# A change to a kernel

A Trainium2 kernel in raw Bass. Each change is traced through the code before it is run; then its result is given, and at the end why.

## The inputs

From the reference program:

~~~python
D_MODEL = 1024
BATCH = 1
SEQ = 512
DEPTH = 2
D_MIX = D_MODEL
D_CONV = D_MIX // 4
D_LRU = D_MIX // 4
D_ATTN = D_MIX // 2
CONV_KERNEL = 31
LRU_HEADS = 4
LRU_HEAD_DIM = D_LRU // LRU_HEADS
LRU_CONV = 4
LRU_C = 8.0
HEAD_DIM = 64
N_Q_HEADS = D_ATTN // HEAD_DIM
N_KV_HEADS = 2
GQA_REP = N_Q_HEADS // N_KV_HEADS
KV_DIM = N_KV_HEADS * HEAD_DIM
WINDOW = 128
BLOCK = 128
REL_BUCKETS = 32
REL_MAX_DIST = 128
D_FF = 2816
ALPHA = (2.0 * DEPTH) ** 0.25
BETA = (8.0 * DEPTH) ** -0.25
LN_EPS = 1e-5
D_IN = 2 * D_CONV + 2 * D_LRU + D_ATTN + 2 * KV_DIM
DEPTH_2 = 1
CTX_LEN = 256
GRID_W = 64
CHUNK = 128
ROWS_PER_CHUNK = CHUNK // GRID_W
EPS = 1e-6
SSD_HEAD_DIM = 64
SSD_HEADS = D_MODEL // SSD_HEAD_DIM
SSD_WIDTH = SSD_HEADS * SSD_HEAD_DIM
SSD_GROUPS = 4
SSD_STATE = 128
SSD_CONV = 3
DT_MIN = 0.001
DT_MAX = 0.1
GN = SSD_GROUPS * SSD_STATE
N_XBC = SSD_WIDTH + 2 * GN
N_SCAN = N_XBC + 2 * SSD_HEADS
MLP_WIDTH = D_MODEL
MLP_GROUP_DIM = 128
N_EXPERTS = 16
def setup_inputs(seed=0):
    out = dict(first_inputs(seed))
    for name, value in second_inputs(seed + 1).items():
        if name != "x":
            out[name + "_2"] = value
    return out
def setup_inputs(seed=0):
    import zlib
    import numpy as np
    out = dict(_drawn_inputs(seed))
    spreads = {}
    factors = {'lru_bx': 8.0, 'attn_sinks': 6.59, 'c_ctx_2': 2.76, 'd_skip_2': 8.0}
    for name, (base, spread) in spreads.items():
        noise = np.random.default_rng([zlib.crc32(name.encode()), seed]).standard_normal(out[name].shape)
        drawn = base * np.exp(spread * noise) if base else spread * noise
        out[name] = __import__('jax').numpy.asarray(drawn.astype(out[name].dtype))
    for name, factor in factors.items():
        out[name] = (out[name] * factor).astype(out[name].dtype)
    return out
~~~

## The kernel

This version passes the check below. Parts that the changes do not touch are left out, as marked.

~~~python
import concourse.bass as bass
from concourse import mybir
from contextlib import ExitStack
import numpy as np
def first_block_program(nc, d, mem):
    f32 = mybir.dt.float32
    ALU, ACT, AX = mybir.AluOpType, mybir.ActivationFunctionType, mybir.AxisListType
    ALPHA = (2.0 * 2) ** 0.25
    L, KT, FT, T = 2, 8, 22, 512
    HEADS, WIN = 8, 128
    SLOTS, HT, HK = 4, T // 2, FT // 2
    ctx = ExitStack()
    with ctx:
        arena, psum, scratch = mem["arena"], mem["psum"], mem["scratch"]
        cursor = [0]
        def place(*shape):
            size = int(np.prod(shape))
# ... lines 18 to 25 left out
        def sem(name):
            return mem["sem"](name)
        xT = place(KT, T)
# ... lines 29 to 47 left out
        band = place(HEADS, 2 * WIN)
        acc = place(T)
# ... lines 50 to 59 left out
        hid_at = cursor[0]
# ... lines 61 to 79 left out
        rows = prob[0].rearrange("p a b -> p (a b)")[:, 0:768].rearrange("p (a b) -> p a b", b=128)
# ... lines 81 to 87 left out
        x_sum = r_flat.rearrange("p (c k h t) -> p c k h t", c=2, k=4, h=2)
# ... lines 89 to 92 left out
        oblocks = [arena[:, hid_at + 5 * HT * i:hid_at + 5 * HT * (i + 1)].rearrange("p (b t) -> p b t", t=HT)
# ... lines 94 to 98 left out
        def bank(b):
            return psum[:, b, :]
# ... lines 101 to 109 left out
        def words(at, *shape):
            size = int(np.prod(shape))
            v = arena[:, at:at + size]
            if len(shape) == 2:
                return v.rearrange("p (a b) -> p a b", b=shape[1])
            if len(shape) == 3:
                return v.rearrange("p (a b c) -> p a b c", b=shape[1], c=shape[2])
            return v
# ... lines 118 to 130 stand in the diff
            return (4, 2) if i % 2 else (0, 2)
        def four_slots(i):
            lo = 2 if i % 2 else 0
            return snaps[:, lo:lo + 4, :].rearrange("p s (i t) -> p s i t", t=128)
        def raw_of(at, i):
            slot = (at + 2 * i) % SLOTS
            base = ring_at + slot * 2048
# ... lines 138 to 145 stand in the diff
            return cur[:, c:c + 1]
        x_in, rows_in, more_rows, oh_in, sink_in, e_out, band_in = map(sem, (
            "x_in", "rows_in", "more_rows", "oh_in", "sink_in", "e_out", "band_in"))
        consts, x_tr, par_tr, par_ok, e_mm, e_ok, y_exp, y_in, lam_ok = map(sem, (
            "consts", "x_tr", "par_tr", "par_ok", "e_mm", "e_ok", "y_exp", "y_in", "lam_ok"))
        ada_in, ada_mm, ada_out, ada_rows_in, ada_tr, silu_ok, par2_ok = map(sem, (
            "ada_in", "ada_mm", "ada_out", "ada_rows_in", "ada_tr", "silu_ok", "par2_ok"))
# ... lines 153 to 158 stand in the diff
        cur_ready = sem("cur_ready")
        finer_ready, prod_done, snap_done, mult_done = map(sem, ("finer_ready", "prod_done", "snap_done", "mult_done"))
        acc_ready, centre_done, diff_ready, sq_ready, delta_done, delta_sq, var_done, small_var, std_ready = map(
            sem, ("acc_ready", "centre_done", "diff_ready", "sq_ready", "delta_done", "delta_sq",
                  "var_done", "small_var", "std_ready"))
        rstd_small, rstd_done, norm_ready = map(sem, ("rstd_small", "rstd_done", "norm_ready"))
        gw_ready, gw_used, xc_ready, gate_mm, gates_ready, decay_ready, m2_ready, mult_ready = map(
            sem, ("gw_ready", "gw_used", "xc_ready", "gate_mm", "gates_ready", "decay_ready",
                  "m2_ready", "mult_ready"))
        lru_ready = sem("lru_ready")
        half_done, acc2_ready, x_lo, tail_done = sem("half_done"), sem("acc2_ready"), sem("x_lo"), sem("tail_done")
        h_diff, h_delta, h_dsq, h_var, h_small, h_std, h_rstd, h_spread, h_norm = map(sem, (
            "h_diff", "h_delta", "h_dsq", "h_var", "h_small", "h_std", "h_rstd", "h_spread", "h_norm"))
        out_sums, y_sums, out_first, out_free, out_res = map(
            sem, ("out_sums", "y_sums", "out_first", "out_free", "out_res"))
        conv_ready, cmean_done, cdiff, csq, cvar_done, cstd, cnorm, y_act, y_dve = map(sem, (
            "conv_ready", "cmean_done", "cdiff", "csq", "cvar_done", "cstd", "cnorm", "y_act",
            "y_dve"))
        s_done, s_used, max_ready, exp_ready, prob_ready, tr_done, pt_ready, o_done, o_used = map(
            sem, ("s_done", "s_used", "max_ready", "exp_ready", "prob_ready", "tr_done",
                  "pt_ready", "o_done", "o_used"))
        UP, OUT, PAIRS, BF = HK, 14, 3, 7
        PARTS = ((0, 3), (3, 3), (6, 3), (9, 2))
        DOWN = 4 * len(PARTS)
        FFN_U, MIX_U = 2 * UP + DOWN, OUT + 1 + PAIRS + 2
        LAYER_U = 2 * FFN_U + MIX_U
        def ffn_at(f):
            return f // 2 * LAYER_U + f % 2 * (FFN_U + MIX_U)
# ... lines 187 to 199 left out
        def landed(g):
            return 16 * sum(loads_of(h) for h in range(g % SLOTS, g + 1, SLOTS))
# ... lines 202 to 211 left out
        def set_at(f, m):
            return 4 * ((m + (f == 2)) % 2)
# ... lines 214 to 224 left out
        def _(sp):
# ... lines 226 to 248 left out
            def ffn_loads(f):
                l, s, at = f // 2, f % 2, ffn_at(f)
# ... lines 251 to 258 left out
                with sp.Fori(1, UP // 2) as i:
                    for p in range(2):
                        pair(i * 2 + p, i * 4 + (at + 2 * p), at + 2 * p, True)
                pair(UP - 1, at + 2 * UP - 2, at + 2 * UP - 2, True)
                for u in range(DOWN):
                    g = at + 2 * UP + u
                    q, (k0, n) = u // 4, PARTS[u % 4]
# ... lines 266 to 272 left out
                    if u == 2:
                        ada_load(6 * f)
                    if u >= 4 and u % 2 == 0:
                        a = 6 * f + (u - 4) // 2
# ... lines 277 to 283 stand in the diff
                      .then_inc(band_in, 16)
            for l in range(L):
                ffn_loads(2 * l)
                if l:
# ... lines 288 to 334 left out
        def _(pool):
# ... lines 336 to 353 left out
            for l in range(1, L):
# ... lines 355 to 359 left out
                for name in ("conv_dw_b", "conv_ln_g", "conv_ln_b", "lru_conv_w", "lru_conv_b",
# ... lines 361 to 364 left out
                    pool.dma_start(rows[at:at + n, 2 * l, :], src).then_inc(more_rows, 16)
# ... lines 366 to 369 left out
            for name, n in (("c_2", 8), ("c_ctx_2", 8), ("ada_b_2", 48), ("norm1_w_2", 8), ("norm2_w_2", 8),
                            ("conv_b_2", 16), ("ssd_norm_w_2", 8), ("final_norm_w_2", 8)):
                v = d[name] if len(d[name].shape) == 1 else d[name][0]
                pool.dma_start(rows[at:at + n, 4, :], v.rearrange("(k p) -> k p", p=128)).then_inc(more_rows, 16)
# ... lines 374 to 376 left out
            def sum_tiles(l, n):
# ... lines 378 to 389 left out
                if n == 1:
# ... lines 391 to 393 left out
                    pool.tensor_tensor(acc, rT[:, 4, :], rT[:, 5, :], ALU.add).then_inc(acc2_ready, 1)
# ... lines 395 to 412 left out
        def _(pe):
            pe.sem_inc(set_free[0], 1)
# ... lines 415 to 443 left out
            def norm_stats(n):
# ... lines 445 to 457 left out
                pe.matmul(bank(at + 1), onesD, rT[:, 7, :], start=False, stop=True).then_inc(delta_done, 1)
# ... lines 459 to 512 left out
            def up_raw(f, m, k0, k1):
# ... lines 514 to 516 left out
                if k0 == 0:
                    pe.wait_ge(w_ready[slot], landed(g))
                    pe.wait_ge(set_free[m], f * 8 + 1)
# ... lines 520 to 526 left out
            def first_halves(l, h, j0, j1):
                for side in range(2):
                    g = mix_at(l) + side
                    if h == 0 and j0 == 0:
                        pe.wait_ge(w_ready[g % SLOTS], landed(g))
# ... lines 532 to 560 left out
            def up_rest(f, m, slot):
                b0 = set_at(f, m)
                wv, sv = w_blocks(slot, 4), w_sums(m, 4)
                pe.wait_ge(sums_ready, f * FFN_U + m + 1)
# ... lines 565 to 576 left out
            def ada_chunk(f, j):
# ... lines 578 to 582 left out
                pe.wait_ge(set_free[(q + 1) % 2], f * 8 + 7 + (q + 1) // 2)
# ... lines 584 to 588 left out
            def ada_columns():
                pe.wait_ge(ada_rows_in, 64 * 24)
                for h in range(2):
                    for g in range(4):
                        mm = pe.matmul(psum[:, set_at(3, 0) + 1, 48 * h:48 * h + 48],
# ... lines 594 to 597 left out
            def products(b0, wv, sv, k, right, first, last, sums_of=None, only=None):
# ... lines 599 to 602 left out
                for i, (b, c, w, x) in enumerate(left):
# ... lines 604 to 607 left out
                    mm = pe.matmul(psum[:, b0 + b, c:c + HT], w, right(x), start=(first and c == 0),
                                   stop=last, skip_group_check=True)
                return mm
            def fine_product(b0, w, extra, x, fine, first):
                w = w.rearrange("p f (d k c) -> p f d k c", d=2, c=128)
                extra = extra.rearrange("p s (k c) -> p s k c", c=128)
                for n in range(7):
                    for k in range(2):
                        left, right = ((w[:, 0, 1, k, :], x(2 + k, 0)), (extra[:, 1, k, :], fine[:, 2, k, :]),
                                       (w[:, 1, 1, k, :], fine[:, 3, k, :]), (extra[:, 0, k, :], fine[:, 0, k, :]),
                                       (w[:, 0, 0, k, :], x(k, 0)), (w[:, 1, 0, k, :], fine[:, 1, k, :]),
                                       (extra[:, 2, k, :], x(2 + k, 1)))[n]
# ... lines 620 to 667 stand in the diff
                for k in range(4):
                    if k_waits:
                        pe.wait_ge(x_ready, (0, 16, 24, 40)[f] + 2 * k + 2)
                    right = {B11: xT[:, k, 0:HT], B21: xT[:, k + 4, 0:HT], B22: xT[:, k + 4, HT:],
                             T1: x_sum[:, 0, k, 0, :], T3: x_sum[:, 0, k, 1, :],
                             T2: x_sum[:, 1, k, 0, :], T4: x_sum[:, 1, k, 1, :]}
# ... lines 674 to 677 left out
            def ffn(f):
                at = ffn_at(f)
                for m in range(2):
                    if f:
                        up_rest(f, m, (at + m) % SLOTS)
                        continue
# ... lines 684 to 690 stand in the diff
                    q, (k0, n) = u // 4, PARTS[u % 4]
                    pe.wait_ge(sums_ready, f * FFN_U + 2 * UP + u + 1)
                    if u % 4 == 0:
                        pe.wait_ge(set_free[q % 2], f * 8 + 7 + q // 2)
# ... lines 695 to 708 left out
                    for only in ((True, False) if q == 0 else (None,)):
                        if only is False:
                            pe.wait_ge(hid_ready, f * 4 + u + 1)
                        for k in range(n):
                            mm = products(set_at(f, q % 2), wv, sv, k, lambda b: hid[:, b, k0 + k, :],
# ... lines 714 to 743 left out
            def scores(l, n):
# ... lines 745 to 750 left out
                first = 0 if n else WIN
# ... lines 752 to 790 left out
            def mixer(l):
                def value_tile(t):
                    g = mix_at(l) + 11
                    if t == 0:
                        pe.wait_ge(w_ready[g % SLOTS], landed(g))
# ... lines 796 to 802 left out
                def unit(n, j0=0, j1=KT):
                    side, g = n % 2, mix_at(l) + n
                    if j0 == 0:
                        pe.wait_ge(w_ready[g % SLOTS], landed(g))
# ... lines 807 to 832 left out
                def out_first_part():
                    g = pair_at(l, 0)
                    pe.wait_ge(w_ready[g % SLOTS], landed(g))
# ... lines 836 to 861 left out
                def out_half(i, h):
                    g = tile_at(l, i)
                    if h == 0:
                        pe.wait_ge(w_ready[g % SLOTS], landed(g))
# ... lines 866 to 938 left out
        def _(act):
# ... lines 940 to 943 left out
            for l in range(1):
# ... lines 945 to 949 left out
                for name in ("conv_dw_b", "conv_ln_g", "conv_ln_b", "lru_conv_w", "lru_conv_b",
# ... lines 951 to 954 left out
                    act.dma_start(rows[at:at + n, 2 * l, :], src).then_inc(rows_in, 16)
# ... lines 956 to 960 left out
            for j, k in enumerate(NORM_ORDER):
                act.wait_ge(x_tr, j + 1)
                act.copy(xT[:, k, :], bank(6 + j % 2)).then_inc(x_ready, 1)
# ... lines 964 to 974 left out
            def norm(n, g):
                act.wait_ge(diff_ready, n * 4 + 4)
                for k in (6, 7):
                    act.activation(xT[:, k, :], rT[:, k, :], ACT.Square).then_inc(sq_ready, 1)
# ... lines 979 to 987 left out
            def half_norm(n, g):
                def squares(h):
# ... lines 990 to 993 left out
                    act.activation(xT[:, 6:8, half(h)], rT[:, 6:8, half(h)], ACT.Square).then_inc(sq_ready, 1)
# ... lines 995 to 1026 left out
            def ffn(f):
                at = ffn_at(f)
                def first_product(to, g, b0):
                    act.wait_ge(unit_done, g + 1)
                    act.copy(to, psum[:, b0, 0:HT]).then_inc(first_ready, 1)
                def snapshot(to, b0):
                    act.copy(snaps[:, to, :], psum[:, b0:b0 + 2, :].rearrange("p b c -> p (b c)")[:, 0:896])\
                       .then_inc(snap_done, 1)
                def silu(i):
                    if i:
                        act.wait_ge(set_free[(i + 1) % 2], f * 8 + 3 + (i - 1) // 2)
                    else:
                        act.wait_ge(set_free[0], f * 8 + 2)
                    gate, _ = gate_up(i)
                    both = snaps[:, gate:gate + 2, 0:T]
                    act.activation(both, both, ACT.Silu).then_inc(silu_done, 1)
# ... lines 1043 to 1067 stand in the diff
                        act.wait_ge(e_ok, 1)
                        act.dma_start(scratch[h:h + 1], erow[h:h + 1, :].unsqueeze(1).to_broadcast([1, 128, 3 * WIN]))\
                           .then_inc(e_out, 16)
                silu(UP - 1)
                n = f // 2 * 3 + f % 2 * 2
                act.activation(junk, eps_ln, ACT.Sqrt)
                for q in range(4):
                    if q == 3:
                        early_squares(n)
                    else:
                        for j in (2 * q, 2 * q + 1):
                            a, b = 6 * f + j, set_at(f, (q + 1) % 2) + j % 2
# ... lines 1080 to 1082 left out
                            act.copy(ada_part, psum[:, b, 0:256]).then_inc(ada_out, 1)
                    first_product(blocks[q % 2][:, 4, :], at + 2 * UP + 4 * q + 3, set_at(f, q % 2))
# ... lines 1085 to 1088 left out
            def exps(l, n):
                act.wait_ge(max_ready, l * 4 + n + 1)
                first = 0 if n else WIN
                for h in range(HEADS):
                    p = prob[n][:, h, first:]
# ... lines 1094 to 1096 left out
            def copies(l, n):
                for r in range(4):
                    act.wait_ge(tr_done, l * 16 + n * 4 + r + 1)
                    first = 0 if n else 1
# ... lines 1101 to 1107 left out
            def mixer(l):
                def put(n):
# ... lines 1110 to 1123 left out
                    act.activation(out, bank(mix_bank(l, n)), func, scale=scale).then_inc(bank_free[n % 2], 1)
# ... lines 1125 to 1146 left out
                act.activation(conv_rstd, bank(3), ACT.Sqrt, bias=eps_conv).then_inc(cstd, 1)
# ... lines 1148 to 1166 left out
                for p in range(PAIRS):
                    act.wait_ge(unit_done, pair_at(l, p) + 1)
                    act.copy(oblocks[p % 2][:, 4, :], psum[:, pair_set(p), 0:HT]).then_inc(out_first, 1)
# ... lines 1170 to 1178 left out
        def _(dve):
# ... lines 1180 to 1188 left out
            def early_diffs(n):
# ... lines 1190 to 1192 left out
                for p in range(2 if n % 3 == 1 else 3):
                    two = rT[:, 2 * p:2 * p + 2, :]
                    dve.tensor_tensor(two, two, centre, ALU.subtract).then_inc(diff_ready, 1)
# ... lines 1196 to 1199 left out
            def norm(n, f):
# ... lines 1201 to 1212 left out
                dve.tensor_tensor(vstd, psum[:, NORM_AT[n] + 2, 0:128], dsq, ALU.subtract).then_inc(small_var, 1)
# ... lines 1214 to 1234 left out
            def half_norm(n):
                f = n // 3 * 2 + n % 3 // 2
                out, b0 = blocks[1], set_at(f, 1)
                def lo_pair():
# ... lines 1239 to 1247 left out
                    dve.scalar_tensor_tensor(out=rT[:, 6:8, 0:HT], in0=out[:, 0:3:2, :], scalar=0.5 / ALPHA,
                                             in1=xT[:, 6:8, 0:HT], op0=ALU.mult, op1=ALU.add).then_inc(h_diff, 1)
# ... lines 1250 to 1253 left out
                def hi_second():
                    dve.wait_ge(tail_done, f * 2 + 2)
                    dve.tensor_tensor(out[:, 1, :], out[:, 1, :], psum[:, b0 + 1, 0:HT], ALU.add)\
                       .then_inc(set_free[1], 1)
                    dve.drain()
                    dve.scalar_tensor_tensor(out=rT[:, 6:8, HT:], in0=out[:, 1:4:2, :], scalar=0.5 / ALPHA,
                                             in1=xT[:, 6:8, HT:], op0=ALU.mult, op1=ALU.add).then_inc(diff_ready, 1)
# ... lines 1261 to 1268 left out
                def minus_delta(h, k):
                    dve.wait_ge(h_delta, n * 4 + 2 * h + 2)
                    both = rT[:, k:k + 5:4, half(h)]
# ... lines 1272 to 1345 left out
            def sums(side, slot, n, loaded, done, wv=None, ready=sums_ready):
                dve.wait_ge(w_ready[slot], loaded)
                if done is not None:
                    dve.wait_ge(unit_done, done)
                wv, sv = w_blocks(slot, n) if wv is None else wv, w_sums(side, n)
                a11, a12, a21, a22 = wv[:, 0, :, 0, :], wv[:, 1, :, 0, :], wv[:, 0, :, 1, :], wv[:, 1, :, 1, :]
                dve.tensor_tensor(sv[:, 0, :, :], a21, a22, ALU.add)
                dve.tensor_tensor(a21, a11, a21, ALU.subtract)
                dve.drain()
                dve.tensor_tensor(sv[:, 1, :, :], sv[:, 0, :, :], a11, ALU.subtract)
                dve.drain()
                dve.tensor_tensor(sv[:, 2, :, :], a12, sv[:, 1, :, :], ALU.subtract).then_inc(ready, 1)
# ... lines 1358 to 1360 left out
            def collect(m, ready, b0):
                dve.wait_ge(first_ready, ready)
                collect_into(blocks[m], b0).then_inc(set_free[m], 1)
# ... lines 1364 to 1374 left out
            def collect_first(f, m):
                b0 = set_at(f, m)
                ps = psum[:, b0:b0 + 4, :].rearrange("p b (h t) -> p (b h) t", h=2)
                base = snaps_at + 2 * m * 896
                def two(at, step):
                    return arena[:, base + at:base + at + 2 * step].rearrange("p (a b) -> p a b", b=step)[:, :, 0:HT]
                def one(at):
                    return words(base + at, HT)
# ... lines 1383 to 1385 left out
                dve.tensor_tensor(two(0, T), twice(T), ps[:, 1:3, :], ALU.add)
                dve.drain()
                dve.tensor_tensor(two(896, HT), twice(T), ps[:, 4:6, :], ALU.add)
                dve.drain()
# ... lines 1390 to 1396 stand in the diff
                    x = x4.rearrange("p (d k) (q c) -> p d k q c", d=2, q=2)
                    low = x4[:, 0:2, :].rearrange("p k (q c) -> p q k c", q=2)
                    dve.tensor_tensor(out[:, 0:2], x[:, :, :, 1, :], low, ALU.subtract)
# ... lines 1400 to 1406 stand in the diff
                    dve.wait_ge(w_ready[(at + 2 * i + m) % SLOTS], landed(at + 2 * i + m))
                dve.tensor_tensor(s1, raw[:, 1, 0], raw[:, 1, 1], ALU.add)
                return dve.tensor_tensor(raw[:, 1, 0], raw[:, 0, 0], raw[:, 1, 0], ALU.subtract)
            def coarse_second(at, i):
                raw, _ = raw_of(at, i)
                dve.tensor_tensor(s2, s1, raw[:, 0, 0], ALU.subtract)
            def coarse_third(at, i):
                raw, _ = raw_of(at, i)
                dve.tensor_tensor(s4_of(i), raw[:, 0, 1], s2, ALU.subtract)
            def fine_sums(at, i, which):
                _, base = raw_of(at, i)
                first, step = (base, ada_slot_at + 512 - base) if which == 0 else (base + 2048, 512)
                def of(f2, d2):
                    at = first + f2 * 1024 + d2 * 256
                    return arena[:, at:at + 2 * step].rearrange("p (m s) -> p m s", s=step)[:, :, 0:256]
                a11, a12, a21, a22 = of(0, 0), of(0, 1), of(1, 0), of(1, 1)
                more = w_extra[:, 2 * which:2 * which + 2, :, :]
                dve.tensor_tensor(more[:, :, 0, :], a21, a22, ALU.add)
                dve.tensor_tensor(a21, a11, a21, ALU.subtract)
                dve.drain()
# ... lines 1427 to 1439 stand in the diff
                dve.drain()
                dve.tensor_tensor(v[:, :, 1, :], v[:, :, 4, :], v[:, :, 6, :], ALU.add)
# ... lines 1442 to 1449 stand in the diff
                dve.drain()
                ins = [snaps[:, s:s + 2, 0:T].rearrange("p h (f t) -> p h f t", f=2) for s in (gate, up)]
                dve.tensor_tensor(hid[:, B11:B11 + 4, i, :].rearrange("p (f h) t -> p h f t", f=2), ins[0], ins[1],
                                  ALU.mult).then_inc(mult_done, 1)
            def ffn(f):
                at = ffn_at(f)
                def hid_sums(part):
                    k0, n = PARTS[part]
                    def of(b, count=1, step=1):
                        return hid[:, b:b + (count - 1) * step + 1:step, k0:k0 + n, :]
                    dve.tensor_tensor(of(T1, 2, 2), of(T3, 2, 2), of(B11, 2), ALU.subtract)
                    dve.drain()
                    dve.tensor_tensor(of(T2), of(B22), of(T1), ALU.subtract)
                    dve.drain()
                    dve.tensor_tensor(of(T4), of(B21), of(T2), ALU.subtract).then_inc(hid_ready, 1)
                finer_x(0)
                coarse_first(at, 1).then_inc(finer_ready, 1)
# ... lines 1467 to 1472 left out
                fine_sums(at, 1, 0)
                finer_x(1)
                finer_x(2)
# ... lines 1476 to 1501 stand in the diff
                hid_sums(0)
                sums(1, n % SLOTS, PARTS[1][1], landed(n), at + 2 * UP)
                hid_sums(1)
                unfold(f, UP - 1)
                n = f // 2 * 3 + f % 2 * 2
                for u in range(DOWN):
                    g, q = at + 2 * UP + u, u // 4
                    if f < 3 and u == 12:
                        dve.drain()
                    if u + 2 < DOWN:
                        sums(side_of(f, u + 2), (g + 2) % SLOTS, PARTS[(u + 2) % 4][1], landed(g + 2), g + 1)
                    elif f == 1 and u + 2 == DOWN:
                        first_sums(f + 1, 0)
                    if u == 0:
                        dve.drain()
                        hid_sums(2)
                        gated(f, UP - 1)
# ... lines 1519 to 1523 left out
                    if u == 14 and f == 3:
                        put_modulation(set_at(f, 0) + 1)
                    if u % 4 == 3 and (f == 3 or q < 3):
                        collect(q % 2, f * 6 + 2 + q + 1, set_at(f, q % 2))
# ... lines 1528 to 1539 left out
            def scores(l, n):
                b, first = n % 2, 0 if n else WIN
# ... lines 1542 to 1544 left out
                dve.tensor_tensor(p, ps[:, :, first:], band[:, :, first:], ALU.add).then_inc(s_used, 1)
# ... lines 1546 to 1550 left out
                dve.tensor_tensor(esink[:, b, :], sink_of[0], mx[:, b, :], ALU.subtract)
                dve.tensor_scalar(nmx[:, b, :], mx[:, b, :], -1.0, None, ALU.mult).then_inc(max_ready, 1)
            def normalise(l, n):
                b, first = n % 2, 0 if n else WIN
                p = prob[n][:, :, first:]
# ... lines 1556 to 1560 left out
                dve.tensor_tensor(p, p, rsum[:, b, :].unsqueeze(2).to_broadcast([128, HEADS, 256 - first]),
                                  ALU.mult).then_inc(prob_ready, 1)
            def taps(out, pad, n, w, bias, first=0, end=None, tiles=(0, 1)):
                for c in range(first, n if end is None else end):
# ... lines 1565 to 1573 left out
                    if c < n - 1:
                        dve.drain()
                return last
            sink_of = [None]
# ... lines 1578 to 1584 stand in the diff
                    if t == 0:
                        dve.memset(cpad[:, :, 0:30], 0.0)
                        dve.memset(lpad[:, :, 0:3], 0.0)
                    dve.tensor_tensor(cpad[:, t, 30:], sg[:, t, :], bank(mix_bank(l, 2 * t)), ALU.mult)\
# ... lines 1589 to 1597 left out
                for t in range(2):
                    dve.tensor_tensor(conv[:, t, :], conv[:, t, :], bank(2), ALU.subtract)\
# ... lines 1600 to 1641 left out
                dve.tensor_tensor(ysum[:, 1], yT[:, 4:8, HT:], ysum[:, 0], ALU.subtract).then_inc(y_sums, 1)
                dve.drain()
                dve.tensor_tensor(ysum[:, 3], yT[:, 4:8, 0:HT], ysum[:, 1], ALU.subtract).then_inc(y_sums, 1)
                dve.tensor_tensor(ysum[:, 2], yT[:, 4:8, HT:], yT[:, 0:4, HT:], ALU.subtract).then_inc(y_sums, 1)
# ... lines 1646 to 1666 left out
            dve.tensor_copy(erow[0:HEADS, WIN:2 * WIN], psum[0:HEADS, 5, 0:WIN]).then_inc(e_ok, 1)
            dve.drain()
            dve.sem_inc(set_free[1], 1)
# ... lines 1670 to 1702 left out
def second_mixer_program(nc, d, mem):
    f32 = mybir.dt.float32
    ALU, ACT, AX = mybir.AluOpType, mybir.ActivationFunctionType, mybir.AxisListType
    KT, T, C = 8, 512, 256
# ... lines 1707 to 1711 left out
    with ctx:
        arena, psum = mem["arena"], mem["psum"]
        cursor = [0]
        def place(*shape):
            size = int(np.prod(shape))
# ... lines 1717 to 1724 left out
        def sem(name):
            return mem["sem"]("m_" + name)
# ... lines 1727 to 1763 left out
        before = arena[:, scan_at:scan_at + 4096]
# ... lines 1765 to 1787 left out
        HT = T // 2
# ... lines 1789 to 1801 left out
        def bank(b):
            return psum[:, b, :]
# ... lines 1804 to 1812 left out
        s = {n: sem(n) for n in names}
        w_ready = [sem("w_ready0"), sem("w_ready1")]
        bank_free = [sem("bank_free0"), sem("bank_free1")]
        unit_done = s["unit_done"]
# ... lines 1817 to 1821 left out
        joint_in = [sem("joint_in0"), sem("joint_in1"), sem("joint_in2")]
# ... lines 1823 to 1826 left out
        mem["expert_in"] = [nc.alloc_semaphore(f"expert_in{i}") for i in range(len(mem["expert_slots"]))]
# ... lines 1828 to 1832 left out
        def _(sp):
# ... lines 1834 to 1899 left out
            for u in range(16, 20):
                joint_load(u, "w_o_2", (u - 16) * 256)
                if u < 19:
                    sp.wait_ge(unit_done, JOINT + u)
                    for n in range(4 * (u - 16), 4 * (u - 16) + 4):
                        name, j, e = ("w_gate_2", "w_up_2")[n // KT], n % KT // 2, n % 2
                        src = d[name][0, e, j * 256:(j + 1) * 256, :]
                        sp.dma_start(early[n], src.rearrange("(p r) c -> p r c", r=2)).then_inc(mem["expert_in"][n], 16)
        @block.gpsimd
        def _(pool):
# ... lines 1910 to 1951 left out
        def _(pe):
# ... lines 1953 to 2211 left out
        def _(act):
# ... lines 2213 to 2217 left out
            def unit_copies(pair, pad, width):
                for side in range(2):
                    act.wait_ge(unit_done, pair * 2 + side + 3)
                    act.copy(pad[:, side, 1:1 + width], psum[:, side, 0:width]).then_inc(bank_free[side], 1)
# ... lines 2222 to 2238 left out
            def token_copies(n, round0):
                for r in range(3 * n):
# ... lines 2241 to 2243 left out
                    act.copy(to, bank(6 + r % 2)).then_inc(s["tr_used"], 1)
# ... lines 2245 to 2277 left out
            def u_out(m, k):
                act.wait_ge(unit_done, m + 3)
                act.activation(uT[:, k, :], bank(m % 2), ACT.Gelu_apprx_tanh).then_inc(bank_free[m % 2], 1)
# ... lines 2281 to 2296 left out
            def silu_z(n):
# ... lines 2298 to 2300 left out
                act.activation(z_at(n), bank(n % 2), ACT.Silu).then_inc(bank_free[n % 2], 1)
# ... lines 2302 to 2352 left out
            for u in range(20):
                act.wait_ge(unit_done, JOINT + u + 3)
                act.copy(blocks[u % 4][:, 4, :], psum[:, 4 * (u % 2), 0:HT]).then_inc(s["first_ok"], 1)
# ... lines 2356 to 2360 left out
        def _(dve):
# ... lines 2362 to 2442 left out
            def weigh(k):
                way, t, _, _ = all_steps[k]
# ... lines 2445 to 2582 left out
            def weight_sums(u):
# ... lines 2584 to 2588 left out
                a11, a12, a21, a22 = wv[:, 0, :, 0, :], wv[:, 1, :, 0, :], wv[:, 0, :, 1, :], wv[:, 1, :, 1, :]
# ... lines 2590 to 2594 left out
                dve.tensor_tensor(sv[:, 2, :, :], a12, sv[:, 1, :, :], ALU.subtract).then_inc(s["sums_ok"], 1)
# ... lines 2596 to 2645 left out
            for u in range(20):
# ... lines 2647 to 2663 left out
                elif u % 4 >= 2:
                    j = u // 4
                    gate = blocks[u % 4 - 2][:, 0:4, :].rearrange("p b t -> p (b t)")
# ... lines 2667 to 2680 left out
def experts_program(nc, d, mem):
    f32 = mybir.dt.float32
    ALU, ACT, AX = mybir.AluOpType, mybir.ActivationFunctionType, mybir.AxisListType
    KT, T, NT, E, CAP, D = 8, 512, 4, 16, 64, 1024
    PAIRS, SLOTS, UNITS = E // 2, 18, 24
    ctx = ExitStack()
    with ctx:
        arena, psum = mem["arena"], mem["psum"]
# ... lines 2689 to 2691 left out
        def place(*shape):
            size = int(np.prod(shape))
# ... lines 2694 to 2748 left out
        s = {n: mem["sem"]("e_" + n) for n in (
# ... lines 2750 to 2754 left out
        w_ready = mem["expert_in"] + [mem["sem"](f"e_w_ready{i}") for i in range(len(mem["expert_in"]), SLOTS)]
        def landed(n):
            return 16 * (n // SLOTS + 1)
# ... lines 2758 to 2761 left out
        def _(sp):
# ... lines 2763 to 2794 left out
        def _(pool):
# ... lines 2796 to 2809 left out
        def _(pe):
# ... lines 2811 to 2887 left out
            def both_experts(bank0, x, n, j):
                for e in range(2):
                    pe.wait_ge(w_ready[(n + e) % SLOTS], landed(n + e))
# ... lines 2891 to 2963 left out
        def _(act):
# ... lines 2965 to 2972 left out
            act.copy(logit_part, psum[:, 2, :]).then_inc(s["part_ok"], 1)
            def rows_out(rounds):
                for r in rounds:
                    act.wait_ge(s["tok_tr"], r + 1)
                    to = res_tok[:, r // 2, :] if r < 2 * NT else gate_row
                    act.copy(to[:, (r % 2) * 512:(r % 2 + 1) * 512], psum[:, 6 + r % 2, :]).then_inc(s["tok_ok"], 1)
# ... lines 2979 to 2989 left out
            act.copy(by_row.rearrange("p w k -> p (w k)"), psum[:, 5, 0:2 * KT]).then_inc(s["perm_ok"], 1)
            act.wait_ge(s["slot_ok"], 1)
            act.copy(aff_rows, psum[0:E, 0, :]).then_inc(s["aff_copied"], 1)
# ... lines 2993 to 3000 left out
            for q in range(PAIRS):
# ... lines 3002 to 3005 left out
                act.copy(hidT[:, 0:4, :].rearrange("p k c -> p (k c)"), psum[:, 0, :]).then_inc(s["hT_act"], 1)
# ... lines 3007 to 3018 left out
        def _(dve):
# ... lines 3020 to 3104 left out
            def add_back(q, m, bank):
                dve.wait_ge(s["sc_done"], q * 8 + (m + 1))
                part = res_tok[:, m // 2, (m % 2) * 512:(m % 2 + 1) * 512]
                dve.tensor_tensor(part, part, psum[:, bank, :], ALU.add).then_inc(s["res_ok"], 1)
# ... lines 3109 to 3158 left out
    nc.clear_and_free_semaphores(mem["expert_in"])
# ... lines 3160 to 3174 left out
def build(nc, d):
    f32 = mybir.dt.float32
    size = 53000
    scratch = nc.dram_tensor("band_scratch", (8, 128, 384), f32, kind="Internal").ap()
    d["res_scratch"] = nc.dram_tensor("residual_scratch", (128, 8, 512), f32, kind="Internal").ap()
    with ExitStack() as ctx:
        mem = {"arena": ctx.enter_context(nc.sbuf_tensor("arena", [128, size], f32)),
               "psum": ctx.enter_context(nc.psum_tensor("psum", [128, 8, 512], f32)),
               "scratch": scratch, "size": size}
        for program in (first_block_program, second_mixer_program, experts_program):
            sems = []
            def sem(name):
                sems.append(nc.alloc_semaphore(name))
                return sems[-1]
            mem["sem"] = sem
# ... lines 3190 to 3206 left out
~~~

## The check

Each version is built for the chip and then run in the instruction-level simulator with its race detector on. The run must end, and the outputs must be finite and agree with the reference within bounds. A version can fail by a data race, a semaphore race, a deadlock, NaN or inf, wrong values, a read of memory that it has not written, or a refusal by the build. The simulator fills memory that was never written with NaN and refuses most reads of bytes that still belong to an earlier tile.

## Change 1, to the kernel above

~~~diff
--- before.py
+++ after.py
@@ -118,13 +118,15 @@
         hid_block = HK * HT
         free_at = hid_at + 5 * hid_block
         finer = [words(at, 4, 2, 128) for at in (hid_at, hid_at + 1024, free_at, free_at + 1024)]
-        p5_even = words(hid_at + 2048, T)
-        p5_odd = acc
+        p5_room = acc
+        fifth_extra = words(hid_at + 2048, 3, 256)
+        finer.append(band.rearrange("p a b -> p (a b)")[:, 3 * WIN:3 * WIN + 1024]
+                     .rearrange("p (a b c) -> p a b c", a=4, b=2))
         x_at = free_at + 2048
         w_extra = words(x_at, 4, 3, 256)
         snaps_at = x_at + 4 * 768
         snaps = words(snaps_at, 6, 7 * 128)
-        assert 2048 + T <= hid_block and snaps_at + 6 * 896 <= mem["size"]
+        assert 2048 + 768 <= hid_block and snaps_at + 6 * 896 <= mem["size"]
         s12 = ada_slot_flat.rearrange("p (f s x) -> p s f x", f=2, s=2)
         s1, s2 = s12[:, 0, :, :], s12[:, 1, :, :]
         def gate_up(i):
@@ -138,8 +140,10 @@
             return arena[:, base:base + 4096].rearrange("p (g f d x) -> p g d f x", g=2, f=2, d=2), base
         def s4_of(i):
             return words(wsum_at + (0 if i % 2 else 1536), 2, 512)
-        def p5_of(i):
-            return p5_odd if i % 2 else p5_even
+        def snaps_ahead(f, i):
+            return f * 41 + (0 if i == 1 else 4 * i - 3)
+        def prods_ahead(f, i):
+            return f * 49 + (0 if i == 1 else 5 * i - 6)
         LNG, LNB, CB, CG, CBB, LW, LB, BA, BX, LAM, CW, C8, NC8 = (
             0, 24, 48, 50, 52, 54, 62, 64, 66, 68, 70, 132, 134)
         def col(c):
@@ -153,6 +157,7 @@
         w_ready = [sem(f"w_ready{i}") for i in range(SLOTS)]
         bank_free = [sem("bank_free0"), sem("bank_free1")]
         set_free = [sem("set_free0"), sem("set_free1")]
+        fifth_x, fifth_ready = sem("fifth_x"), sem("fifth_ready")
         unit_done, x_ready, silu_done = sem("unit_done"), sem("x_ready"), sem("silu_done")
         sums_ready, xs_ready, hid_ready, first_ready, r_ready = map(sem, (
             "sums_ready", "xs_ready", "hid_ready", "first_ready", "r_ready"))
@@ -277,7 +282,7 @@
                         if a % 6 < 5:
                             ada_load(a + 1)
                         ada_send(a)
-                if f == 0:
+                if f % 2 == 0:
                     sp.wait_ge(e_out, 16 * HEADS)
                     sp.dma_start(band, bass.AP(scratch.tensor, scratch.offset + WIN - 1,
                                                [[3 * WIN - 1, 128], [128 * 3 * WIN, HEADS], [1, 2 * WIN]]))\
@@ -620,48 +625,67 @@
                         mm = pe.matmul(psum[:, b0 + n // 4, n % 4 * 128:n % 4 * 128 + 128], left, right,
                                        start=(first and k == 0 and n % 4 == 0), stop=False, skip_group_check=True)
                 return mm
-            def plain_product(b, w, x, first):
+            def plain_product(b, w, x, first, rows=(0, 1)):
                 w = w.rearrange("p f (k c) -> p f k c", c=128)
-                for f2 in range(2):
+                for f2 in rows:
                     for k in range(4):
                         mm = pe.matmul(psum[:, b, f2 * HT:f2 * HT + HT], w[:, f2, k, :], x(k),
                                        start=(first and f2 == 0 and k == 0), stop=False, skip_group_check=True)
                 return mm
+            def of_sum(c, h):
+                return lambda k, q: x_sum[:, c, k, h, q * 128:q * 128 + 128]
+            def low_x(k, q):
+                return xT[:, k, q * 128:q * 128 + 128]
+            def high_x(k, q):
+                return xT[:, k + 4, HT + q * 128:HT + q * 128 + 128]
+            def first_fine_unit(f):
+                at, b0 = ffn_at(f), set_at(f, 0)
+                raw, _ = raw_of(at, 1)
+                n = snaps_ahead(f, 1)
+                pe.wait_ge(finer_ready, f * 5 + 2)
+                pe.wait_ge(set_free[0], f * 8 + 2)
+                plain_product(b0 + 3, s1, lambda k: x_sum[:, 0, k, 0, :], True).then_inc(prod_done, 1)
+                pe.wait_ge(sums_ready, f * FFN_U + 3)
+                fine_product(b0, raw[:, 0, 0], w_extra[:, 0], low_x, finer[0], True).then_inc(prod_done, 1)
+                pe.wait_ge(finer_ready, f * 5 + 3)
+                pe.wait_ge(snap_done, n + 2)
+                fine_product(b0, s2, w_extra[:, 1], of_sum(1, 0), finer[1], False).then_inc(prod_done, 1)
+                plain_product(b0 + 2, raw[:, 0, 1], lambda k: xT[:, k + 4, 0:HT], True).then_inc(unit_done, 1)
+                pe.wait_ge(sums_ready, f * FFN_U + 4)
+                pe.wait_ge(snap_done, n + 3)
+                pe.wait_ge(finer_ready, f * 5 + 4)
+                fine_product(b0, raw[:, 1, 0], w_extra[:, 2], of_sum(0, 1), finer[2], False).then_inc(prod_done, 1)
+                plain_product(b0 + 3, s4_of(1), lambda k: xT[:, k + 4, HT:], False)
+                pe.wait_ge(snap_done, n + 4)
+                pe.wait_ge(finer_ready, f * 5 + 5)
+                fine_product(b0, raw[:, 1, 1], w_extra[:, 3], of_sum(1, 1), finer[3], False).then_inc(unit_done, 1)
             def fine_unit(f, i):
-                at, j, m = ffn_at(f), f * 10 + i - 1, (i + 1) % 2
+                at, m = ffn_at(f), (i + 1) % 2
                 b0 = set_at(f, m)
                 raw, _ = raw_of(at, i)
-                def of_sum(c, h):
-                    return lambda k, q: x_sum[:, c, k, h, q * 128:q * 128 + 128]
-                if i == 1:
-                    pe.wait_ge(finer_ready, f * 5 + 2)
-                else:
-                    pe.wait_ge(sums_ready, f * FFN_U + 2 * i + 1)
+                n = snaps_ahead(f, i)
+                def fifth(rows):
+                    return plain_product(b0 + 3, s1, lambda k: x_sum[:, 0, k, 0, :], True, rows)
+                def second(rows):
+                    return plain_product(b0 + 2, raw[:, 0, 1], lambda k: xT[:, k + 4, 0:HT], True, rows)
+                pe.wait_ge(sums_ready, f * FFN_U + 2 * i + 1)
                 pe.wait_ge(set_free[m], f * 8 + 2 + (i - 1) // 2)
-                if i == 1:
-                    plain_product(b0 + 3, s1, lambda k: x_sum[:, 0, k, 0, :], True).then_inc(prod_done, 1)
-                    pe.wait_ge(sums_ready, f * FFN_U + 2 * i + 1)
-                    fine_product(b0, raw[:, 0, 0], w_extra[:, 0], lambda k, q: xT[:, k, q * 128:q * 128 + 128],
-                                 finer[0], True).then_inc(prod_done, 1)
-                    pe.wait_ge(finer_ready, f * 5 + 3)
-                    pe.wait_ge(snap_done, 5 * j + 2)
-                else:
-                    fine_product(b0, raw[:, 0, 0], w_extra[:, 0], lambda k, q: xT[:, k, q * 128:q * 128 + 128],
-                                 finer[0], True).then_inc(prod_done, 1)
-                    plain_product(b0 + 3, s1, lambda k: x_sum[:, 0, k, 0, :], True).then_inc(prod_done, 1)
-                    pe.wait_ge(snap_done, 5 * j + 1)
+                fine_product(b0, raw[:, 0, 0], w_extra[:, 0], low_x, finer[0], True).then_inc(prod_done, 1)
+                fifth((0,))
+                pe.wait_ge(snap_done, n + 1)
                 fine_product(b0, s2, w_extra[:, 1], of_sum(1, 0), finer[1], False).then_inc(prod_done, 1)
-                plain_product(b0 + 2, raw[:, 0, 1], lambda k: xT[:, k + 4, 0:HT], True).then_inc(unit_done, 1)
+                fifth((1,)).then_inc(prod_done, 1)
                 pe.wait_ge(sums_ready, f * FFN_U + 2 * i + 2)
-                pe.wait_ge(snap_done, 5 * j + 3)
-                if i == 1:
-                    pe.wait_ge(finer_ready, f * 5 + 4)
+                pe.wait_ge(snap_done, n + 2)
                 fine_product(b0, raw[:, 1, 0], w_extra[:, 2], of_sum(0, 1), finer[2], False).then_inc(prod_done, 1)
-                plain_product(b0 + 3, s4_of(i), lambda k: xT[:, k + 4, HT:], False)
-                pe.wait_ge(snap_done, 5 * j + 4)
-                if i == 1:
-                    pe.wait_ge(finer_ready, f * 5 + 5)
-                fine_product(b0, raw[:, 1, 1], w_extra[:, 3], of_sum(1, 1), finer[3], False).then_inc(unit_done, 1)
+                second((0,))
+                pe.wait_ge(snap_done, n + 3)
+                fine_product(b0, raw[:, 1, 1], w_extra[:, 3], of_sum(1, 1), finer[3], False).then_inc(prod_done, 1)
+                second((1,)).then_inc(unit_done, 1)
+                pe.wait_ge(snap_done, n + 4)
+                pe.wait_ge(fifth_x, f + 1)
+                pe.wait_ge(fifth_ready, f * 9 + i - 1)
+                fine_product(b0, s4_of(i), fifth_extra, high_x, finer[4], True).then_inc(unit_done, 1)
             def up_unit(f, m, slot, k_waits):
                 b0 = set_at(f, m)
                 wv, sv = w_blocks(slot, 4), w_sums(m, 4)
@@ -684,7 +708,8 @@
                     pe.wait_ge(sums_ready, f * FFN_U + m + 1)
                     pe.wait_ge(set_free[m], f * 8 + 1)
                     up_unit(f, m, (at + m) % SLOTS, m == 0)
-                for i in range(1, UP):
+                first_fine_unit(f)
+                for i in range(2, UP):
                     fine_unit(f, i)
                 for u in range(DOWN):
                     g = at + 2 * UP + u
@@ -1043,25 +1068,23 @@
                 for m in range(2):
                     first_product(snaps[:, 2 * m, T:T + HT], at + m, set_at(f, m))
                 for i in range(1, UP):
-                    j, b0 = f * 10 + i - 1, set_at(f, (i + 1) % 2)
+                    n, b0 = prods_ahead(f, i), set_at(f, (i + 1) % 2)
                     gate, up = gate_up(i)
+                    act.wait_ge(prod_done, n + 1)
                     if i == 1:
-                        act.wait_ge(prod_done, 4 * j + 1)
-                        act.copy(p5_of(i), bank(b0 + 3)).then_inc(snap_done, 1)
-                        act.wait_ge(prod_done, 4 * j + 2)
-                        snapshot(gate, b0)
-                    else:
-                        act.wait_ge(prod_done, 4 * j + 1)
-                        snapshot(gate, b0)
-                        act.wait_ge(prod_done, 4 * j + 2)
-                        act.copy(p5_of(i), bank(b0 + 3)).then_inc(snap_done, 1)
-                    act.wait_ge(prod_done, 4 * j + 3)
+                        act.copy(p5_room, bank(b0 + 3)).then_inc(snap_done, 1)
+                        act.wait_ge(prod_done, n + 2)
+                    snapshot(gate, b0)
+                    act.wait_ge(prod_done, n + (3 if i == 1 else 2))
                     snapshot(gate + 1, b0)
                     silu(i - 1)
-                    act.wait_ge(prod_done, 4 * j + 4)
+                    act.wait_ge(prod_done, n + 4)
                     act.wait_ge(mult_done, f * UP + i)
                     snapshot(up + 1, b0)
-                    act.wait_ge(unit_done, at + 2 * i + 2)
+                    if i == 1:
+                        act.wait_ge(unit_done, at + 4)
+                    else:
+                        act.wait_ge(prod_done, n + 5)
                     snapshot(up, b0)
                     if f == 0 and 2 <= i < 2 + HEADS:
                         h = i - 2
@@ -1390,7 +1413,8 @@
                 dve.tensor_tensor(one(896), one(896), ps[:, 6, :], ALU.add)
                 dve.tensor_tensor(two(HT, 896), twice(896 + HT), ps[:, 3:5, :], ALU.add).then_inc(set_free[m], 1)
             def finer_x(*which):
-                x4s = xT[:, 0:4, 0:HT], x_sum[:, 1, :, 0, :], x_sum[:, 0, :, 1, :], x_sum[:, 1, :, 1, :]
+                x4s = (xT[:, 0:4, 0:HT], x_sum[:, 1, :, 0, :], x_sum[:, 0, :, 1, :], x_sum[:, 1, :, 1, :],
+                       xT[:, 4:8, HT:])
                 for n in which:
                     x4 = x4s[n]
                     out = finer[n].rearrange("p t (k c) -> p t k c", c=128) if len(finer[n].shape) == 3 else finer[n]
@@ -1400,7 +1424,8 @@
                     dve.drain()
                     dve.tensor_tensor(out[:, 2], x[:, 1, :, 1, :], out[:, 0], ALU.subtract)
                     dve.drain()
-                    dve.tensor_tensor(out[:, 3], x[:, 1, :, 0, :], out[:, 2], ALU.subtract).then_inc(finer_ready, 1)
+                    dve.tensor_tensor(out[:, 3], x[:, 1, :, 0, :], out[:, 2], ALU.subtract)\
+                       .then_inc(fifth_x if n == 4 else finer_ready, 1)
             def coarse_first(at, i):
                 raw, _ = raw_of(at, i)
                 for m in range(2):
@@ -1427,13 +1452,28 @@
                 dve.tensor_tensor(more[:, :, 1, :], more[:, :, 0, :], a11, ALU.subtract)
                 dve.drain()
                 dve.tensor_tensor(more[:, :, 2, :], a12, more[:, :, 1, :], ALU.subtract).then_inc(sums_ready, 1)
+            def fifth_sums(i):
+                w = s4_of(i)
+                a11, a12, a21, a22 = w[:, 0, 0:256], w[:, 0, 256:512], w[:, 1, 0:256], w[:, 1, 256:512]
+                dve.tensor_tensor(fifth_extra[:, 0, :], a21, a22, ALU.add)
+                dve.tensor_tensor(a21, a11, a21, ALU.subtract)
+                dve.drain()
+                dve.tensor_tensor(fifth_extra[:, 1, :], fifth_extra[:, 0, :], a11, ALU.subtract)
+                dve.drain()
+                dve.tensor_tensor(fifth_extra[:, 2, :], a12, fifth_extra[:, 1, :], ALU.subtract)\
+                   .then_inc(fifth_ready, 1)
             def unfold(f, i):
                 b0 = set_at(f, (i + 1) % 2)
                 gate, up = gate_up(i)
                 v = four_slots(i)
                 def wide(n):
                     return v[:, :, n:n + 1, :].to_broadcast([128, 4, 2, 128])
-                dve.wait_ge(snap_done, 5 * (f * 10 + i - 1) + 5)
+                dve.wait_ge(snap_done, snaps_ahead(f, i + 1))
+                if i > 1:
+                    dve.wait_ge(unit_done, ffn_at(f) + 2 * i + 2)
+                    dve.tensor_tensor(snaps[:, gate + 1, :], snaps[:, gate + 1, :],
+                                      psum[:, b0:b0 + 2, :].rearrange("p b c -> p (b c)")[:, 0:896], ALU.add)
+                    dve.drain()
                 dve.tensor_tensor(v[:, :, 0:2, :], wide(4), v[:, :, 0:2, :], ALU.add)
                 dve.drain()
                 dve.tensor_tensor(v[:, :, 4:6, :], wide(1), v[:, :, 3:6:2, :], ALU.add)
@@ -1442,8 +1482,9 @@
                 dve.tensor_tensor(v[:, :, 2:4, :], wide(5), v[:, :, 2:4, :], ALU.add)
                 dve.drain()
                 both = snaps[:, gate:gate + 2, 0:T]
-                dve.tensor_tensor(both, both, psum[:, b0 + 2:b0 + 4, :], ALU.add).then_inc(set_free[(i + 1) % 2], 1)
-                dve.tensor_tensor(snaps[:, up + 1, 0:T], snaps[:, up + 1, 0:T], p5_of(i), ALU.add)
+                dve.tensor_tensor(both, both, psum[:, b0 + 2:b0 + 4, :], ALU.add)
+                dve.tensor_tensor(snaps[:, up + 1, 0:T], snaps[:, up + 1, 0:T], p5_room if i == 1 else bank(b0 + 3),
+                                  ALU.add).then_inc(set_free[(i + 1) % 2], 1)
             def gated(f, i):
                 gate, up = gate_up(i)
                 dve.wait_ge(silu_done, f * UP + i + 1)
@@ -1476,26 +1517,35 @@
                 fine_sums(at, 1, 1)
                 finer_x(3)
                 for i in range(1, UP):
-                    j = f * 10 + i - 1
+                    n = prods_ahead(f, i)
                     if i == 1:
                         collect_first(f, 1)
                     else:
                         unfold(f, i - 1)
-                        fine_sums(at, i, 1)
+                        if i == 2:
+                            fine_sums(at, i, 1)
+                        fifth_sums(i)
+                        gated(f, i - 1)
                     if i + 1 < UP:
-                        dve.wait_ge(prod_done, 4 * j + 2)
+                        dve.wait_ge(prod_done, n + (1 if i == 1 else 3))
                         coarse_first(at, i + 1)
                     else:
-                        n = at + 2 * UP
-                        sums(0, n % SLOTS, PARTS[0][1], landed(n), at + 2 * i)
-                    gated(f, i - 1)
+                        g = at + 2 * UP
+                        sums(0, g % SLOTS, PARTS[0][1], landed(g), at + 2 * i)
+                    if i == 1:
+                        gated(f, 0)
                     if i + 1 < UP:
-                        dve.wait_ge(prod_done, 4 * j + 3)
+                        dve.wait_ge(prod_done, n + 3)
                         coarse_second(at, i + 1)
                         dve.drain()
                         coarse_third(at, i + 1)
                         dve.drain()
                         fine_sums(at, i + 1, 0)
+                        if i == 1:
+                            finer_x(4)
+                        else:
+                            dve.wait_ge(prod_done, n + 5)
+                            fine_sums(at, i + 1, 1)
                 n = at + 2 * UP + 1
                 dve.wait_ge(unit_done, at + 2 * UP)
                 dve.drain()
@@ -1578,7 +1628,7 @@
             def mixer(l):
                 if l == 0:
                     dve.wait_ge(sink_in, 16)
-                    dve.wait_ge(band_in, 16)
+                dve.wait_ge(band_in, 16 * l + 16)
                 sink_of[0] = sinks[:, l * HEADS:(l + 1) * HEADS]
                 for t in range(2):
                     dve.wait_ge(bank_free[1], l * BF + t + 1)
~~~

### Trace

**Step 1. The hunks in order.**
- Layout: `p5_room = acc`; `fifth_extra` is 768 words at `hid_at + 2048`; `finer[4]` is words 384 to 1408 of `band`.
- `snaps_ahead`, `prods_ahead`: 41 snapshots and 49 products per f. New semaphores `fifth_x`, `fifth_ready`.
- SP: the band DMA is issued for f = 0 and 2.
- PE: `plain_product` takes `rows`; unit 1 becomes `first_fine_unit`; units 2 to 10 get a finer product of `s4_of(i)` in banks b0 and b0+1.
- ACT: new `prod_done` values; in the loop the `unit_done` wait and the P5 copy stay for i = 1 only.
- DVE: `finer_x(4)`, `fifth_sums`, an `unfold` that reads PSUM, a new loop order, and `band_in` at 16·l+16.

**Step 2. Product counts.** `first_fine_unit` increments `prod_done` four times: P5, fine0, fine1, fine2. `fine_unit` increments it at fine0, fine1, `fifth((1,))`, fine2 and fine3, five times. The total is 4 + 9·5 = 49. `prods_ahead` gives 0 for i = 1, 4 for i = 2 and 44 for i = 10, which agrees. `unit_done` still gets two per i, so it reads at+22 after i = 10.

**Step 3. Snapshot counts.** i = 1 makes five (P5, gate, gate+1, up+1, up) and later ones four, so 5 + 36 = 41. `snaps_ahead(f, 2)` = 5 and `snaps_ahead(f, 11)` = 41, which is what `unfold` waits for. `fifth_ready`: i = 2..10 gives nine, and PE waits f·9+i−1, that is 1..9. `finer_ready` stays at five because n == 4 goes to `fifth_x`.

**Step 4. `sums_ready`.** Up sums give 2, `fine_sums(at,1,·)` 3 and 4, trip 1 gives 5. Trip 2 gives 6, then (3,0) = 7 and (3,1) = 8. Trip 9 gives 21 and 22, and trip 10's `sums(0, ...)` gives 23. PE wants 2i+1 and 2i+2, then 2·UP+1 = 23. The order of which sum is which also matches.

**Step 5. Can the new order lock?** Trip i of DVE: `unfold(i-1)`, `fifth_sums(i)`, `gated(i-1)`, wait n+3, coarse sums, wait n+5. `gated(i-1)` needs `silu(i-1)`, which needs `prod_done` n+1 and n+2 and the `set_free` of `unfold(i-1)`. PE reaches n+2 on `sums_ready` 2i+1 from trip i−1, `set_free` from `unfold(i-2)` and ACT's gate copy. Then n+3 needs nothing more. n+5 needs snapshot n+3, which needs `mult_done` f·11+i, already given by `gated(i-1)`. fine4 needs snapshot n+4, `fifth_x` (trip 1) and `fifth_ready` (given before `gated`). In trip 2, fine2 waits for 6, which DVE issues right after `unfold(1)`. At i = 10, `sums(0)` waits for at+20, already met. No cycle.

**Step 6. Snapshot against PE in one bank.** ACT copies banks b0, b0+1 after fine0 (n+1) while PE writes b0+3; fine1 waits snapshot n+1. After fine1 PE writes b0+3, and fine2 waits n+2. After fine2 PE writes b0+2, and fine3 waits n+3. After fine3 PE writes b0+2, and fine4 waits n+4. In i = 1, fine1 waits n+2, which covers the P5 copy and the gate copy. DVE reads b0, b0+1 after `unit_done` at+2i+2, and the next user of the set waits `set_free`. That increment now sits on the last PSUM reader, the up+1 add; the earlier read is on the same queue, and ScalarE/VectorE queues are strict FIFO by the Trainium skill's PSUM page.

**Step 7. Split groups.** `fifth((0,))` starts bank b0+3 at f2 = 0, k = 0. `fifth((1,))` has start false on columns 256 to 511. Does it add to old data? The PSUM page of the Trainium skill says a first matmul clears the bits of the whole 2 KiB bank and that a later one overwrites where the bit is clear. So it overwrites; fine1 between them lies in other banks. fine4 with first=True starts at n = 0 and n = 4, the first write of each bank.

**Step 8. Values.** Before, b0+3 ended as P5 plus s4·x22. Now it holds P5, and s4·x22 stands in seven-part form. `unfold` adds that to `snaps[:, gate + 1]` before the linear unfolding, then b0+2, b0+3 are added to gate, gate+1, and b0+3 (P5) to up+1. The sums are equal. `fifth_sums` cuts rows and 256-column halves as `fine_sums` does through `of(f2, d2)`; `high_x` and `finer_x(4)` both use `xT[:, 4:8, HT:]`. i = 1 keeps the old form and reads `p5_room`. Each add has one PSUM tensor.

**Step 9. Overwrites.** s1: last read is `fifth((1,))` = n+3 (n+1 for i = 1), awaited before `coarse_first`. s2 and `w_extra[0:2]`: fine1, at most n+3. `w_extra[2:4]`: fine3 = n+5, awaited; trip 2 relies on `unfold(1)` through ACT's wait for at+4. `s4_of(i+1)` replaces `s4_of(i-1)`, whose fine4 ended before `unfold(i-1)` passed. `fifth_extra` has the same cover. `fifth_sums` changes s4 in place, and PE waits `fifth_ready`; `coarse_third` is followed by a drain. `raw[:, 0, 1]` is last read before the first `unit_done`, so slot reuse is covered.

**Step 10. `fifth_extra` in hid.** 2048+768 = 2816 = 11·256, exactly one block. `gated` writes B11..B11+3, which cannot include block 0, since `finer[0]` lives there through the loop. `hid_sums(0)` comes after the wait for at+22, behind the last fine4.

**Step 11. `finer[4]` in band.** Does a DMA overwrite it in use? For f = 0 and 2 SP issues it after the DOWN loads; their wait lines are left out, but a slot reload for u = 15 must follow unit at+33, past every fine unit. Mixer 0 reads band on DVE before `finer_x(4)` of f = 1 on the same engine. f = 2 overwrites band, then the DMA restores it, and `mixer(1)` waits for 32. The second DMA cannot satisfy the wait for 16, being issued after mixer 0. f = 3 damages it after its last read. `scratch` is not rewritten on the shown lines. The offset of 384 words equals the width of `erow`, whose placement is left out, as are any other early tenants of band.

**Step 12. Weighing.** Counts, order, PSUM groups and values all close. The riskiest new access is DVE's write of `finer[4]` into `band`, closed by `dve.wait_ge(band_in, 16 * l + 16)` and the second DMA; unseen aliases of band remain the only doubt. The forecast is a pass.

Verdict before the run: it passes the check (chance of passing: 84 in 100).

### Result

The version failed with a data race.

~~~text
RaceCondition: Single-core race (core 0)
READ(arena) without proper synchronization with prior op WRITE(arena) which is DVE instruction #113, but this READ is only synchronized with DVE instructions through #111.
Prior Instruction I-9459 : DVE TensorTensor wait:S[w_ready3]>=64 out=[dt.float32@arena_set+25021:[[53000, 128], [1024, 2], [1, 512]]] in=[dt.float32@arena_set+14722:[[53000, 128], [1024, 2], [1, 512]], dt.float32@arena_set+15234:[[53000, 128], [1024, 2], [1, 512]]] op=AluOpType.add 
Current Instruction I-9462 : DVE TensorTensor wait:S[prod_done]>=7 out=[dt.float32@arena_set+25533:[[53000, 128], [1024, 2], [1, 512]]] in=[dt.float32@arena_set+25021:[[53000, 128], [1024, 2], [1, 512]], dt.float32@arena_set+12674:[[53000, 128], [1024, 2], [1, 512]]] op=AluOpType.subtract 
~~~

## Trying a fix

The steps weigh semaphores and overwrites but miss a read after a write on DVE itself. The prior op, waiting for `w_ready3`, is the `s1` add of `coarse_first` (output 25021). The current op, waiting for `prod_done` 7, is `coarse_second`, which subtracts from `s1` into `s2` (output 25533). Since `prods_ahead(0, 2)` is 4, n + 3 = 7 places this in trip i = 2, with both calls made for unit 3. Previously `gated(f, i - 1)` stood between the calls and its `dve.drain()` separated them. The change moves `gated` ahead of `coarse_first` for i > 1; only trip 1 keeps it between. The `prod_done` wait orders PE, not DVE's own add. A drain must stand directly before `coarse_second`, covering every trip while keeping the new order. `coarse_third`, `fifth_sums` and `unfold` already have their printed drains.

~~~diff
--- before.py
+++ after.py
@@ -1537,4 +1537,5 @@
                     if i + 1 < UP:
                         dve.wait_ge(prod_done, n + 3)
+                        dve.drain()
                         coarse_second(at, i + 1)
                         dve.drain()
~~~

The drain completes the `s1` add before `coarse_second` reads it, in trips 2 to 9 alike; in trip 1 it is merely redundant. It waits only for earlier DVE work, so no semaphore count, space or lock order changes. A fault hidden behind this one is the remaining risk: left-out aliases of `band`, or the band DMA beside `finer[4]`. The recounted waits and the other drains hold, so a pass is likely. Chance of passing: 82 in 100.

The patched version passed the check.

The run confirms that the missing order between the two DVE calls was the only fault the check met; the patched version was not run on a chip. The drain cures it: the `s1` add completes before `coarse_second` reads, and the change stands whole. In trip 1 it is redundant, since `gated(f, 0)` drains there already. The drain need not stand directly before `coarse_second`, as the try says: any place between the `s1` add and that call would order the pair.

## Why change 1 failed

The rule, from the message: a DVE read of a DVE result needs a drain or a semaphore that covers the write. Before the change, the `dve.drain()` in `gated` covered this one.

On the chip, the Trainium skill's VectorE page reports stale same-engine reads, but also that one intervening DVE op removes them. The subtract that ends `coarse_first` is such an op here, so likely only the checker objects; not run.

The trace in hindsight. Step 5 listed "wait n+3, coarse sums" and asked only whether the order could lock. Step 9 checked `s1` against PE's last read and noted that "`coarse_third` is followed by a drain", but never asked what stands between the write of `s1` in `coarse_first` and its read in `coarse_second`. It did not list what the drain inside `gated` had separated before that call moved.

Step 12's "Counts, order, PSUM groups and values all close" was therefore false for order on DVE itself. The counts in steps 2 and 3 hold, and the patched version passed with them unchanged.

To carry over. When a change moves a helper call that contains a drain, list the write and read pairs on that engine that the drain separated, and look for another drain or a wait on the same engine's own result. A wait on another engine's semaphore does not replace it for the checker, unless that semaphore's increment is itself ordered after the write.
